# A change to a kernel

A Trainium2 kernel in Tile. Each change is traced through the code before it is run; then its result is given, and at the end why.

## The inputs

From the reference program:

~~~python
D_MODEL = 2048
BATCH = 1
SEQ = 1024
DEPTH = 1
HEAD_DIM = 64
N_Q_HEADS = D_MODEL // 128
N_KV_HEADS = 4
Q_PER_KV = N_Q_HEADS // N_KV_HEADS
ATTN_W = N_Q_HEADS * HEAD_DIM
KV_W = N_KV_HEADS * HEAD_DIM
WINDOW = 128
BLOCK = 128
SSM_W = D_MODEL // 2
GROUP = 16
N_GROUPS = SSM_W // GROUP
STATE = 64
IN_SIZES = (ATTN_W, KV_W, KV_W, ATTN_W, SSM_W, SSM_W, D_MODEL, D_MODEL)
IN_W = sum(IN_SIZES)
NORM_EPS = 1e-6
kernel_name = "hybrid_swa_sink_s5_gated_merge"
_drawn_inputs = setup_inputs
def setup_inputs(seed: int = 0) -> dict:
    key = jax.random.key(seed)
    ks = jax.random.split(key, 20)
    f32 = jnp.float32
    n = jnp.arange(STATE, dtype=f32)
    x = jax.random.normal(ks[0], (BATCH, SEQ, D_MODEL), f32)
    norm_w = 1.0 + 0.02 * jax.random.normal(ks[1], (D_MODEL,), f32)
    w_in = jax.random.normal(ks[2], (D_MODEL, IN_W), f32) * D_MODEL ** -0.5
    q_norm_w = 1.0 + 0.02 * jax.random.normal(ks[3], (HEAD_DIM,), f32)
    k_norm_w = 1.0 + 0.02 * jax.random.normal(ks[4], (HEAD_DIM,), f32)
    sinks = jax.random.normal(ks[5], (N_Q_HEADS,), f32)
    w_attn_proj = jax.random.normal(ks[6], (ATTN_W, D_MODEL), f32) * ATTN_W ** -0.5
    A_re = -0.5 + 0.01 * jax.random.normal(ks[7], (N_GROUPS, STATE), f32)
    A_im = math.pi * n[None, :] + 0.01 * jax.random.normal(ks[8], (N_GROUPS, STATE), f32)
    log_dt = jax.random.uniform(ks[9], (N_GROUPS,), f32, math.log(1e-3), math.log(1e-1))
    b_scale = (2.0 * GROUP) ** -0.5
    B_re = jax.random.normal(ks[10], (N_GROUPS, STATE, GROUP), f32) * b_scale
    B_im = jax.random.normal(ks[11], (N_GROUPS, STATE, GROUP), f32) * b_scale
    c_scale = (2.0 * STATE) ** -0.5
    C_re = jax.random.normal(ks[12], (N_GROUPS, GROUP, STATE), f32) * c_scale
    C_im = jax.random.normal(ks[13], (N_GROUPS, GROUP, STATE), f32) * c_scale
    D_skip = jax.random.normal(ks[14], (N_GROUPS, GROUP), f32)
    w_glu = jax.random.normal(ks[15], (SSM_W, 2 * SSM_W), f32) * SSM_W ** -0.5
    b_glu = 0.01 * jax.random.normal(ks[16], (2 * SSM_W,), f32)
    w_ssm_proj = jax.random.normal(ks[17], (SSM_W, D_MODEL), f32) * SSM_W ** -0.5
    w_out = jax.random.normal(ks[18], (D_MODEL, D_MODEL), f32) * D_MODEL ** -0.5
    return {"x": x, "norm_w": norm_w, "w_in": w_in, "q_norm_w": q_norm_w,
            "k_norm_w": k_norm_w, "sinks": sinks, "w_attn_proj": w_attn_proj,
            "A_re": A_re, "A_im": A_im, "log_dt": log_dt, "B_re": B_re, "B_im": B_im,
            "C_re": C_re, "C_im": C_im, "D_skip": D_skip, "w_glu": w_glu,
            "b_glu": b_glu, "w_ssm_proj": w_ssm_proj, "w_out": w_out}
def setup_inputs(seed=0):
    import zlib
    import numpy as np
    out = dict(_drawn_inputs(seed))
    spreads = {}
    factors = {'norm_w': 8.0,
     'q_norm_w': 8.0,
     'k_norm_w': 8.0,
     'sinks': 120.986,
     'A_re': 64.0,
     'A_im': 64.0,
     'log_dt': 64.0,
     'B_re': 64.0,
     'B_im': 64.0,
     'C_re': 64.0,
     'C_im': 64.0,
     'b_glu': 56.206}
    for name, (base, spread) in spreads.items():
        noise = np.random.default_rng([zlib.crc32(name.encode()), seed]).standard_normal(out[name].shape)
        drawn = base * np.exp(spread * noise) if base else spread * noise
        out[name] = __import__('jax').numpy.asarray(drawn.astype(out[name].dtype))
    for name, factor in factors.items():
        out[name] = (out[name] * factor).astype(out[name].dtype)
    return out
~~~

## The kernel

This version passes the check below. Parts that the changes do not touch are left out, as marked.

~~~python
import math
from contextlib import ExitStack
import numpy as np
import concourse.bass as bass
import concourse.tile as tile
from concourse import mybir
F32 = mybir.dt.float32
F32R = mybir.dt.float32r
I32 = mybir.dt.int32
U32 = mybir.dt.uint32
AF = mybir.ActivationFunctionType
ALU = mybir.AluOpType
AX = mybir.AxisListType
PSUM = bass.MemoryType.PSUM
DRAM = bass.MemoryType.DRAM
D = 2048
T = 1024
TH = 512
KT = 16
KC = 8
NG = 64
GB = 16
NCH = 128
NEG = -1e30
MAGIC = 12582912.0
RSQ = 1597463007.0
def _build(nc, tc, I, OUT, ctx):
    V, S, G, PE = nc.vector, nc.scalar, nc.gpsimd, nc.tensor
    cp = ctx.enter_context(tc.tile_pool(name="c", bufs=1))
    wp = ctx.enter_context(tc.tile_pool(name="w", bufs=2))
    hp = ctx.enter_context(tc.tile_pool(name="h", bufs=16))
    sp = ctx.enter_context(tc.tile_pool(name="s", bufs=3))
    pm = ctx.enter_context(tc.tile_pool(name="pm", bufs=3, space=PSUM))
    dp = ctx.enter_context(tc.tile_pool(name="d", bufs=1, space=DRAM))
# ... lines 35 to 43 stand in the diff
    def const(name, shape, pool=cp):
        t = pool.tile(list(shape), F32, name="c_" + name, bufs=1)
        nc.gpsimd.dma_start(t, I[name])
        return t
    nw = cp.tile([128, KT], F32, name="nw")
    nc.scalar.dma_start(nw, I["nw"])
    def load_const_r(name, shape):
        raw = sp.tile(list(shape), F32, tag="ev", name="cr_" + name)
        nc.gpsimd.dma_start(raw, I[name])
        t = atp.tile(list(shape), F32R, name="c_" + name, bufs=1)
        V.tensor_copy(t, raw)
        return t
    rstd = [cp.tile([128, TH], F32, name=f"rstd{h}") for h in range(2)]
    def split(src, hi, lo, src2=None):
        S.copy(hi, src)
        V.tensor_tensor(lo, src if src2 is None else src2, hi.bitcast(F32), op=ALU.subtract)
    def rsqrt(y, s, t):
        yi = y.bitcast(I32)
        V.tensor_scalar(yi, s.bitcast(I32), 1, None, op0=ALU.logical_shift_right)
        V.tensor_scalar(yi, yi, -1.0, RSQ, op0=ALU.mult, op1=ALU.add)
        for _ in range(3):
            V.tensor_tensor(t, y, y, op=ALU.mult)
            V.scalar_tensor_tensor(t, t, -0.5, s, op0=ALU.mult, op1=ALU.mult)
            V.scalar_tensor_tensor(y, t, 1.5, y, op0=ALU.add, op1=ALU.mult)
    def load_x(kt, h, tag="x", q=None):
        t = sp.tile([128, TH], F32, tag=tag, bufs=2 if tag == "x" else 3, name="x")
        (q or nc.sync).dma_start(t, I["xT"][kt, :, h * TH:(h + 1) * TH])
        return t
    def load_w(src, parts=1, hi=None, lo=None):
        raw = wp.tile([128, KC, 128], F32, tag="raw", name="wraw")
        if hi is None:
            hi = wp.tile([128, KC, 128], F32R, tag="whi", name="whi")
            lo = wp.tile([128, KC, 128], F32R, tag="wlo", name="wlo")
        for i in range(parts):
            k = slice(i * KC // parts, (i + 1) * KC // parts)
            nc.sync.dma_start(raw[:, k], src[:, k])
            split(raw[:, k], hi[:, k], lo[:, k])
        return hi, lo
    def proj(srcs, rh, rl, done=None):
        if done is not None:
            return done
        ps = pm.tile([128, TH], F32, tag="m", name="ps")
        last = len(srcs) * KC - 1
        for ci, src in enumerate(srcs):
            with tc.high_priority():
                hi, lo = load_w(src)
            for kk in range(KC):
                kt = ci * KC + kk
                PE.matmul(ps, hi[:, kk, :], rh[kt], start=(kt == 0), stop=False)
                PE.matmul(ps, hi[:, kk, :], rl[kt], start=False, stop=False)
            for kk in range(KC):
                kt = ci * KC + kk
                PE.matmul(ps, lo[:, kk, :], rh[kt], start=False, stop=(kt == last))
            yield
        return ps
    def win(n):
        return [I["w_in"][n, :, c * KC:(c + 1) * KC, :] for c in range(2)]
    def hT_tiles():
        return ([hp.tile([128, TH], F32R, tag="hh", name="hh") for _ in range(KT)],
                [hp.tile([128, TH], F32R, tag="hl", name="hl") for _ in range(KT)])
    def build_raw(h):
        hh, hl = [], []
        for kt in range(KT):
            x = load_x(kt, h, tag="ld" if kt % 2 else "x")
            a = hp.tile([128, TH], F32R, tag="hh", name="hh")
            b = hp.tile([128, TH], F32R, tag="hl", name="hl")
            S.activation(a, x, AF.Identity, scale=nw[:, kt:kt + 1])
            V.scalar_tensor_tensor(b, x, nw[:, kt:kt + 1], a.bitcast(F32), op0=ALU.mult, op1=ALU.subtract)
            hh.append(a)
            hl.append(b)
        return hh, hl
    def build_h(h):
        hh, hl = [], []
        for kt in range(KT):
            x = load_x(kt, h, tag="ld" if kt % 2 else "x")
            a = hp.tile([128, TH], F32R, tag="hh", name="hh")
            b = hp.tile([128, TH], F32R, tag="hl", name="hl")
            t = sp.tile([128, TH], F32, tag="ev", name="hn")
            V.scalar_tensor_tensor(t, x, nw[:, kt:kt + 1], rstd[h], op0=ALU.mult, op1=ALU.mult)
            split(t, a, b)
            hh.append(a)
            hl.append(b)
        return hh, hl
    def stats_close(h, acc, ps):
        PE.matmul(ps, onesD, acc, start=True, stop=True)
        s = sp.tile([128, TH], F32, tag="ev", name="ms")
        V.tensor_scalar(s, ps, 1e-6, None, op0=ALU.add)
        t = sp.tile([128, TH], F32, tag="ev", name="nt")
        rsqrt(rstd[h], s, t)
    def sigmoids(n0, dst, hh, hl, scale, a, b):
        for n in range(a, b):
            ps = yield from proj(win(n0 + n), hh, hl)
            sg = sp.tile([128, TH], F32, tag="ev", name="sg")
            V.tensor_tensor(sg, ps, scale, op=ALU.mult)
            S.activation(sg, sg, AF.Sigmoid)
            nc.gpsimd.dma_start(dst[n], sg)
    def gate(n0, dst, hh, hl, scale, by=None):
        for n in range(8):
            ps = yield from proj(win(n0 + n), hh, hl)
            sg = sp.tile([128, TH], F32, tag="ev", name="sg")
            x = sp.tile([128, TH], F32, tag="ev", name="gx")
            V.tensor_tensor(x, ps, scale, op=ALU.mult)
            S.activation(sg, x, AF.Sigmoid)
            V.tensor_tensor(sg, x, sg, op=ALU.mult)
            if by is not None:
                o = sp.tile([128, TH], F32, tag="ld", name="go")
                nc.sync.dma_start(o, by[n])
                V.tensor_tensor(sg, sg, o, op=ALU.mult)
            nc.gpsimd.dma_start(dst[n], sg)
    def uproj(h, hh, hl, done=(), early=0):
        for n in range(8):
            ps = yield from proj(win(12 + n), hh, hl, done[n] if n < len(done) else None)
            if n < early:
                raw = b0.tile([128, TH], F32, tag="x0", bufs=10, name="ur")
                S.copy(raw, ps)
                ps = raw
            ut = sp.tile([128, 8, 64], F32, tag="ev", name="ut")
            src = ps.rearrange("p (c j) -> p j c", j=8)
            V.tensor_tensor(ut, src, rstd[h].rearrange("p (c j) -> p j c", j=8), op=ALU.mult)
            nc.gpsimd.dma_start(UD[n, :, :, 64 * h:64 * h + 64].rearrange("j p c -> p j c"), ut)
    b0 = tc.alloc_tile_pool(name="b0", bufs=1)
# ... lines 165 to 180 left out
        a = hp.tile([128, TH], F32R, tag="hh", name="hh")
        b = hp.tile([128, TH], F32R, tag="hl", name="hl")
        S.activation(a, x, AF.Identity, scale=nw[:, kt:kt + 1])
# ... lines 184 to 187 left out
    def first(kt, n):
        hi, lo = w[n, kt // KC]
# ... lines 190 to 205 left out
    bg = const("bg", (128, 16))
    ps = p0.tile([128, TH], F32, tag="st", bufs=2, name="ps_st")
# ... lines 208 to 215 left out
                sq = sp.tile([128, TH], F32, tag="ev", name="sq")
# ... lines 217 to 219 left out
        ps = p0.tile([128, TH], F32, tag="st", bufs=2, name="ps_st")
        stats_close(1, acc, ps)
    KH, KL, VT, QS, RQ = [None] * 2, [None] * 2, [None] * 2, {}, {}
    def evac(ps, out, h):
        V.tensor_tensor(out, ps, rstd[h], op=ALU.mult)
    def squares(xn):
        sq = atp.tile([128, TH], F32, tag="wk", bufs=4, name="qsq")
        S.activation(sq, xn, AF.Square)
        a = atp.tile([128, TH], F32R, tag="wk", bufs=4, name="sqh")
        b = atp.tile([128, TH], F32R, tag="wk", bufs=4, name="sql")
        split(sq, a, b)
        return a, b
    def kvq(h, hh, hl):
        KH[h] = atp.tile([128, 4, TH], F32R, tag="kh", name="kh")
        KL[h] = atp.tile([128, 2, TH], F32R, tag="kl", name="kl")
        VT[h] = atp.tile([128, 4, 4, 128], F32R, tag="vt", name="vt")
        for p in range(2):
            ps = yield from proj(win(p), hh, hl)
# ... lines 238 to 240 left out
            pk = pa.tile([128, TH], F32, tag="aux", name="pk")
            PE.matmul(pk, blk, a, start=True, stop=False)
            PE.matmul(pk, blk, b, start=False, stop=True)
            s = sp.tile([128, TH], F32, tag="ev", name="ks")
            V.tensor_scalar(s, pk, 1e-6, None, op0=ALU.add)
            y = sp.tile([128, TH], F32, tag="ev", name="ky")
            t = sp.tile([128, TH], F32, tag="ev", name="kt")
            rsqrt(y, s, t)
            kk = atp.tile([128, TH], F32, tag="wk", bufs=4, name="kk")
            V.tensor_tensor(kk, kn, y, op=ALU.mult)
            V.tensor_scalar(kk, kk, kw[:, 0:1], None, op0=ALU.mult)
            e, o = KH[h][:, 2 * p, :], KH[h][:, 2 * p + 1, :]
            S.copy(e[0:64], kk[0:64])
            S.copy(e[64:128], kk[0:64])
            S.copy(o[64:128], kk[64:128])
            S.copy(o[0:64], kk[64:128])
            V.tensor_tensor(KL[h][0:64, p, :], kk[0:64], e[0:64].bitcast(F32), op=ALU.subtract)
            V.tensor_tensor(KL[h][64:128, p, :], kk[64:128], o[64:128].bitcast(F32), op=ALU.subtract)
        for p in range(2):
            ps = yield from proj(win(2 + p), hh, hl)
            vn = atp.tile([128, TH], F32, tag="wk", bufs=4, name="vn")
            evac(ps, vn, h)
            pv = pa.tile([128, 4, 128], F32, tag="aux", name="pvt")
            for b in range(4):
                PE.transpose(pv[:, b, :], vn[:, b * 128:(b + 1) * 128], ident)
            pv4 = pv.rearrange("t b (k d) -> t b k d", k=2)
            split(pv4, VT[h][:, :, 2 * p:2 * p + 2, 0:64], VT[h][:, :, 2 * p:2 * p + 2, 64:128])
        for p in range(2):
            for r in range(4):
                ps = yield from proj(win(4 + 4 * p + r), hh, hl)
# ... lines 271 to 273 left out
                if r == 0:
                    pq = pa.tile([128, TH], F32, tag="aux", name="pq")
                c0 = 128 - 2 * r
                PE.matmul(pq, sel[:, c0:c0 + 128], a, start=(r == 0), stop=False)
                PE.matmul(pq, sel[:, c0:c0 + 128], b, start=False, stop=(r == 3))
                e = atp.tile([128, TH], F32R, tag="qs", bufs=10, name="qe")
                o = atp.tile([128, TH], F32R, tag="qs", bufs=10, name="qo")
                S.activation(e[0:64], qn[0:64], AF.Identity, scale=w8[0:64, 0:1])
                S.activation(o[64:128], qn[64:128], AF.Identity, scale=w8[64:128, 0:1])
                V.scalar_tensor_tensor(e[64:128], qn[0:64], w8[0:64, 0:1], e[0:64].bitcast(F32),
                                       op0=ALU.mult, op1=ALU.subtract)
                V.scalar_tensor_tensor(o[0:64], qn[64:128], w8[64:128, 0:1], o[64:128].bitcast(F32),
                                       op0=ALU.mult, op1=ALU.subtract)
                QS[h, p, r, 0], QS[h, p, r, 1] = e, o
            sq = atp.tile([8, TH], F32, tag="rqs", bufs=1, name="rqs")
            S.copy(sq, pq[0:8])
            pt = pa.tile([128, 4, 128], F32, tag="aux", name="prq")
            for b in range(4):
                PE.transpose(pt[:, b, 0:8], sq[:, b * 128:(b + 1) * 128], ident[0:8, 0:8])
            s = atp.tile([128, 4, 8], F32, tag="rs", bufs=2, name="rs")
            V.tensor_scalar(s, pt[:, :, 0:8], 1e-6, None, op0=ALU.add)
            y = atp.tile([128, 4, 8], F32, tag="rq", bufs=4, name="rq")
            t = atp.tile([128, 4, 8], F32, tag="rt", bufs=2, name="rt")
            rsqrt(y, s, t)
            RQ[h, p] = y
    def attention(h):
        for p in range(2):
            for b in range(4):
                ao = atp.tile([128, 4, 128], F32, tag="ao", name="ao")
                for e in range(2):
                    yield from attention_block(h, p, b, e, ao)
                nc.gpsimd.dma_start(
                    AOD[h][4 * p:4 * p + 4, :, b * 128:(b + 1) * 128].rearrange("r c t -> c r t"), ao)
    def attention_block(h, p, b, e, ao):
        kv = 2 * p + e
        prev = (h, b - 1) if b else (h - 1, 3)
# ... lines 310 to 327 stand in the diff
        else:
            S.copy(sc, psc[:, :, 0:128])
        V.copy_predicated(sc, maskq.unsqueeze(1).to_broadcast([128, 4, 128]), psc[:, :, 128:256])
        m4 = atp.tile([128, 4], F32, tag="m4", name="m4")
        V.reduce_max(m4, sc, axis=AX.X)
        rq = RQ[h, p].rearrange("t b (r e) -> t b e r", e=2)[:, b, e, :]
        V.scalar_tensor_tensor(m4, m4, -1.0, rq, op0=ALU.mult, op1=ALU.mult)
        V.tensor_tensor(m4, m4, nsk[:, 4 * kv:4 * kv + 4], op=ALU.min)
        yield
        den = atp.tile([128, 4], F32, tag="den", name="den")
        es = atp.tile([128, 4], F32, tag="es", name="es")
        V.tensor_tensor(es, m4, sk[:, 4 * kv:4 * kv + 4], op=ALU.add)
        for r in range(4):
            S.activation(sc[:, r, :], sc[:, r, :], AF.Exp, bias=m4[:, r:r + 1],
                         scale=RQ[h, p][:, b, 2 * r + e:2 * r + e + 1], accum_out=den[:, r:r + 1])
        S.activation(es, es, AF.Exp)
        V.tensor_tensor(den, den, es, op=ALU.add)
        V.reciprocal(den, den)
        V.tensor_tensor(sc, sc, den.unsqueeze(2).to_broadcast([128, 4, 128]), op=ALU.mult)
        yield
        pt = pa.tile([128, 4, 128], F32, tag="pt", name="pt")
        for r in range(4):
            PE.transpose(pt[:, r, :], sc[:, r, :], ident)
        ph = atp.tile([128, 4, 128], F32R, tag="ph", bufs=1, name="ph")
        pl = atp.tile([128, 4, 128], F32R, tag="pl", bufs=1, name="pl")
        split(pt, ph, pl)
        parts = []
        for m, (hv, bv) in ((mct, (h, b)), (mpt, prev)):
# ... lines 356 to 358 left out
            a = atp.tile([128, 4, 128], F32R, tag="pa", bufs=2, name="pa")
            G.tensor_tensor(a, ph.bitcast(F32), mb, op=ALU.mult)
            c = atp.tile([128, 4, 128], F32R, tag="pb", bufs=2, name="pb")
            G.tensor_tensor(c, pl.bitcast(F32), mb, op=ALU.mult)
            parts.append((VT[hv][:, bv, kv, :], a, c))
        yield
        po = pa.tile([128, TH], F32, tag="pv", name="po")
        for n, (v, a, c) in enumerate(parts):
            PE.matmul(po, v, a, start=(n == 0), stop=False)
        for n, (v, a, c) in enumerate(parts):
            PE.matmul(po, v, c, start=False, stop=(n == len(parts) - 1))
        ol = atp.tile([64, TH], F32, tag="ol", bufs=1, name="ol")
        S.copy(ol, po[64:128])
        V.tensor_tensor(ao[z:z + 64], po[0:64].rearrange("d (r t) -> d r t", r=4),
                        ol.rearrange("d (r t) -> d r t", r=4), op=ALU.add)
        yield
    def ctable(bp, tt, eng, p1, p2, g0, ng):
        shp = [128, ng, 9, 16]
        ct = bp.tile([128, 8, 9, 16], F32, tag="ct", bufs=2, name="ct")
        u = bp.tile([128, 8, 9, 16], F32, tag="ctu", bufs=1, name="ctu")
        c1 = bp.tile([128, ng, 16], F32, tag="c1", bufs=2, name="c1")
        c2 = bp.tile([128, ng, 16], F32, tag="c2", bufs=2, name="c2")
        nc.sync.dma_start(c1, I["sC1"][:, g0:g0 + ng, :])
        nc.sync.dma_start(c2, I["sC2"][:, g0:g0 + ng, :])
        cb = lambda c: c.unsqueeze(2).to_broadcast(shp)
        pb = lambda q: q.rearrange("p k g -> p g k")[:, g0:g0 + ng, :].unsqueeze(3).to_broadcast(shp)
        tt(ct, cb(c1), pb(p1), ALU.mult, eng)
        tt(u, cb(c2), pb(p2), ALU.mult, eng)
        tt(ct, ct, u, ALU.add, eng)
        return ct
    def ssm_prep(bp, pp):
        def tl(shape, tag, bufs=1, dt=F32, name=None):
            return bp.tile(list(shape), dt, tag=tag, bufs=bufs, name=name or tag)
        def tt(o, a, b, op, eng=None):
            (eng or V).tensor_tensor(o, a, b, op=op)
        def ts(o, a, s1, s2=None, op0=ALU.mult, op1=ALU.add):
            if s2 is None:
# ... lines 396 to 400 left out
        mul, add, sub = ALU.mult, ALU.add, ALU.subtract
        N = 128
        tmp = tl((128, 16, N), "tmp")
        ar, ai, ld, t0, t1, t2, t3, dt, mag, th, sn, cs, z, cr, ci = (tmp[:, n, :] for n in range(15))
        for t, n in ((ar, "sAr"), (ai, "sAi"), (ld, "sLd")):
            nc.gpsimd.dma_start(t, I[n])
        b1, b2 = tl((128, NG, 16), "s1", name="b1"), tl((128, NG, 16), "ct", 2, name="b2")
        for t, n in ((b1, "sB1"), (b2, "sB2")):
            nc.gpsimd.dma_start(t, I[n])
# ... lines 410 to 463 left out
        V.tensor_scalar(k1, ti, 1, None, op0=ALU.bitwise_and)
# ... lines 465 to 467 left out
        V.tensor_scalar(k2, ti, 2, None, op0=ALU.bitwise_and)
# ... lines 469 to 471 left out
        V.tensor_scalar(ti, ti, 1, None, op0=ALU.add)
        V.tensor_scalar(k2, ti, 2, None, op0=ALU.bitwise_and)
# ... lines 474 to 476 left out
        pr, pi = tl((128, 9, N), "pr"), tl((128, 9, N), "pi")
# ... lines 478 to 528 left out
        al, be = tl((128, 9, NG), "al"), tl((128, 9, NG), "be")
# ... lines 530 to 547 left out
        for bt in range(4):
            ks = tl((16, GB, 8, 16), "ks")
            for q in range(GB // 8):
                g0 = bt * GB + q * 8
                ct = ctable(bp, tt, V, p1, p2, g0, 8)
                for qq in range(2):
                    pk = pp.tile([128, 4, 128], F32, tag="pa", bufs=2, name="pk")
# ... lines 555 to 564 left out
    def ssm(bp, pp):
        def tl(shape, tag, bufs=1, dt=F32, name=None):
            return bp.tile(list(shape), dt, tag=tag, bufs=bufs, name=name or tag)
# ... lines 568 to 576 left out
        mul, add, sub = ALU.mult, ALU.add, ALU.subtract
        p1, p2, al, be = (tl((128, 9, NG), n) for n in ("p1", "p2", "al", "be"))
        for n, t in enumerate((p1, p2, al, be)):
            nc.sync.dma_start(t, PTD[n])
        for bt in range(4):
            gs = bt * GB
            uq = tl((128, GB, NCH), "uq", 2)
# ... lines 584 to 586 left out
            X = tl((128, GB, NCH + 1), "X", 2)
            V.memset(X[:, :, 0:1], 0.0)
            for q in range(2):
                g0 = gs + q * 8
                w = [tl((128, 8, 64), n, 1) for n in ("pwr", "pwi", "bre", "bim")]
                for n in range(2):
                    for j in range(8):
                        nc.sync.dma_start(w[n][16 * j:16 * j + 16],
                                          PWD[n, 7 - j, g0:g0 + 8, :].unsqueeze(0).to_broadcast([16, 8, 64]))
                for n, nm in ((2, "sBrT"), (3, "sBiT")):
                    nc.sync.dma_start(w[n], I[nm][:, g0:g0 + 8, :])
                bm = tl((128, 8, 2, 64), "bm", 1)
                u = tl((128, 8, 64), "bmu", 1)
                tt(bm[:, :, 0, :], w[0], w[2], mul, G)
                tt(u, w[1], w[3], mul, G)
                tt(bm[:, :, 0, :], bm[:, :, 0, :], u, sub, G)
                tt(bm[:, :, 1, :], w[0], w[3], mul, G)
                tt(u, w[1], w[2], mul, G)
                tt(bm[:, :, 1, :], bm[:, :, 1, :], u, add, G)
                for qq in range(2):
                    px = pp.tile([128, 4, 128], F32, tag="pa", bufs=2, name="px")
                    for g in range(4):
                        gg = qq * 4 + g
                        PE.matmul(px[:, g, :], bm[:, gg, :, :].rearrange("p a b -> p (a b)"),
                                  uq[:, q * 8 + gg, :], start=True, stop=True)
                    S.copy(X[:, q * 8 + qq * 4:q * 8 + qq * 4 + 4, 1:NCH + 1], px)
                yield
            X4 = X[:, :, 1:NCH + 1].rearrange("p g (s k) -> p g s k", k=8)
# ... lines 615 to 627 left out
            for k in range(1, 8):
                bc = lambda x: x[:, 1, gs:gs + GB].unsqueeze(2).to_broadcast([128, GB, 16])
                step(X4[:, :, :, k], X4[:, :, :, k - 1], bc(al), bc(be), (GB, 16))
                yield
            for s in range(1, 16):
                step(X4[:, :, s, 7], X4[:, :, s - 1, 7], al[:, 8, gs:gs + GB], be[:, 8, gs:gs + GB], (GB,))
                if s % 4 == 3:
                    yield
            for q in range(2):
                shp = [128, 8, 15, 7]
                gl = slice(q * 8, q * 8 + 8)
                bc = lambda x: x.rearrange("p k g -> p g k")[:, gs + q * 8:gs + q * 8 + 8, 1:8] \
                    .unsqueeze(2).to_broadcast(shp)
                step(X4[:, gl, 1:16, 0:7], X4[:, gl, 0:15, 7:8].to_broadcast(shp), bc(al), bc(be), shp[1:])
                yield
            tz = tl((128, GB, 128), "tz", 1)
            for j in range(8):
                nc.sync.dma_start(tz[16 * j:16 * j + 16], KD[:, gs:gs + GB, 128 - 16 * j:256 - 16 * j])
            for q in range(2):
                ct = ctable(bp, tt, G, p1, p2, gs + q * 8, 8)
                yt = tl((128, 8, NCH), "yt", 1)
                for qq in range(2):
                    py = pp.tile([128, 4, 128], F32, tag="pb", bufs=2, name="py")
                    for g in range(4):
                        gg = q * 8 + qq * 4 + g
                        PE.matmul(py[:, g, :], tz[:, gg, :], uq[:, gg, :], start=True, stop=False)
                        PE.matmul(py[:, g, :],
                                  ct[:, qq * 4 + g, 1:9, :].rearrange("p k h -> p (k h)"),
                                  X[:, gg, 0:NCH], start=False, stop=True)
# ... lines 657 to 742 stand in the diff
            s[1] += s[2]
            while s[1] >= 1:
                s[1] -= 1
                if next(s[0], sides) is sides:
                    sides.remove(s)
                    break
    def spawn(gen, rate):
        sides.append([gen, 0.0, rate])
    def drain():
        for s in list(sides):
            for _ in s[0]:
                pass
        sides.clear()
    def drive(gen):
        while True:
            try:
                next(gen)
            except StopIteration as e:
                return e.value
            pull()
    spawn(stats1(), 1.0)
    spawn(ssm_prep(b0, p0), 1.0)
    drive(uproj(0, hh0, hl0, done, 4))
    drive(gate(20, ZD[0], hh0, hl0, rstd[0]))
    drain()
    p0.release()
    b0.release()
    atp = tc.alloc_tile_pool(name="at", bufs=2)
    pa = tc.alloc_tile_pool(name="pa", bufs=1, space=PSUM)
# ... lines 772 to 774 left out
    nc.gpsimd.dma_start(maskq, I["maskq"])
    qw = const("qw", (128, 1), atp)
    kw = const("kw", (128, 1), atp)
    sk = const("sk", (128, 16), atp)
    blk = load_const_r("blk", (128, 128))
    sel = load_const_r("sel", (128, 256))
    w8 = atp.tile([128, 1], F32, name="w8", bufs=1)
    V.tensor_scalar(w8, qw, 0.125, None, op0=ALU.mult)
    nsk = atp.tile([128, 16], F32, name="nsk", bufs=1)
    V.tensor_scalar(nsk, sk, -1.0, None, op0=ALU.mult)
    drive(kvq(0, hh0, hl0))
    spawn(attention(0), 2.2)
    hh, hl = build_raw(1)
    drive(uproj(1, hh, hl))
    drive(kvq(1, hh, hl))
# ... lines 790 to 819 stand in the diff
    f = np.float32
    off = np.cumsum([0, 1024, 256, 256, 1024, 1024, 1024, 2048, 2048])
    ar = np.arange
    heads = [4 * (2 * p + e) + r for p in range(2) for r in range(4) for e in range(2)]
    hc = np.concatenate([ar(64 * h, 64 * h + 64) for h in heads])
    uc = ar(1024).reshape(8, 8, 16).transpose(0, 2, 1).reshape(-1)
    cols = np.concatenate([off[1] + ar(256), off[2] + ar(256), off[0] + hc, off[4] + uc,
                           off[5] + ar(1024), off[3] + hc, off[6] + ar(2048), off[7] + ar(2048)])
    def tiles(w):
        k, n = w.shape
        return cc(w.reshape(k // 128, 128, n // 128, 128).transpose(2, 1, 0, 3))
    o = {}
    o["xT"] = cc(A["x"][0].T).reshape(KT, 128, T)
    o["w_in"] = tiles(A["w_in"][:, cols])
    o["w_attn"] = tiles(A["w_attn_proj"][hc])
    o["w_glu"] = tiles(A["w_glu"])
    o["w_ssm"] = tiles(A["w_ssm_proj"])
    o["w_out"] = tiles(A["w_out"])
# ... lines 838 to 841 left out
    o["bg"] = cc(A["b_glu"].reshape(16, 128).T)
# ... lines 843 to 863 left out
def _program(shapes):
    import concourse.bacc as bacc
    nc = bacc.Bacc("TRN2", target_bir_lowering=False, num_devices=1)
    I = {n: nc.dram_tensor(n, s, mybir.dt.from_np(d), kind="ExternalInput").ap() for n, (s, d) in shapes.items()}
    out = nc.dram_tensor("out", (KT, 128, T), F32, kind="ExternalOutput").ap()
    with tile.TileContext(nc, schedule_with_timeline_sim=True) as tc, ExitStack() as ctx:
        _build(nc, tc, I, out, ctx)
    nc.compile()
    return nc
def kernel(**inputs):
    from concourse.bass_utils import run_bass_kernel_spmd
# ... lines 875 to 879 left out
~~~

## The check

Each version is built for the chip and then run in the instruction-level simulator with its race detector on. The run must end, and the outputs must be finite and agree with the reference within bounds. A version can fail by a data race, a semaphore race, a deadlock, NaN or inf, wrong values, a read of memory that it has not written, or a refusal by the build. The simulator fills memory that was never written with NaN and refuses most reads of bytes that still belong to an earlier tile. Tile gives a tile its slot at its first write; tiles of one tag take their slots in the order in which the code first writes them, while other ready work may be reordered; a deadlock over slots is found when the kernel is built.

## Change 1, to the kernel above

~~~diff
--- before.py
+++ after.py
@@ -35,9 +35,15 @@
     AOD = [dp.tile([8, 128, TH], F32, name=f"aod{h}") for h in range(2)]
     AGD = [dp.tile([8, 128, TH], F32, name=f"agd{h}") for h in range(2)]
     ZD = [dp.tile([8, 128, TH], F32, name=f"zd{h}") for h in range(2)]
-    GD = dp.tile([16, 128, TH], F32, name="gd")
+    GD = [dp.tile([16, 128, TH], F32, name=f"gd{h}") for h in range(2)]
+    GSD = [dp.tile([16, 128, TH], F32, name=f"gsd{h}") for h in range(2)]
+    PD = [dp.tile([16, 128, TH], F32, name=f"pd{h}") for h in range(2)]
+    SD = [dp.tile([8, 128, TH], F32, name=f"sd{h}") for h in range(2)]
+    MD = [dp.tile([16, 128, TH], F32, name=f"md{h}") for h in range(2)]
+    CBD = {n: dp.tile([4, k, 128, TH], F32, name="cb" + n) for n, k in (("y", 4), ("a", 4), ("s", 4), ("m", 8))}
+    QD = [dp.tile([8, 128, TH], F32, name=f"qd{n}") for n in range(3)]
     UD = dp.tile([8, 8, 128, NCH], F32, name="ud")
-    YD = dp.tile([NG * 16, 8, NCH], F32, name="yd")
+    YD = dp.tile([2, NG * 16, 8, 64], F32, name="yd")
     PWD = dp.tile([2, 8, NG, 64], F32, name="pwd")
     PTD = dp.tile([4, 128, 9, NG], F32, name="ptd")
     KD = dp.tile([16, NG, 256], F32, name="kd")
@@ -310,18 +316,18 @@
         first = prev[0] < 0
         psc = pa.tile([128, 4, 256], F32, tag="sc", name="psc")
         z = 64 * e
+        spans = [(slice(0, 256), h, slice((b - 1) * 128, (b + 1) * 128))] if b else [(slice(128, 256), h, slice(0, 128))]
+        if not b and not first:
+            spans.append((slice(0, 128), prev[0], slice(384, 512)))
+        qb = [QS[h, p, r, e][:, b * 128:(b + 1) * 128] for r in range(4)]
         for r in range(4):
-            q = QS[h, p, r, e]
-            qb = q[:, b * 128:(b + 1) * 128]
-            if b:
-                spans = [(psc[:, r, :], h, slice((b - 1) * 128, (b + 1) * 128))]
-            else:
-                spans = [(psc[:, r, 128:256], h, slice(0, 128))]
-                if not first:
-                    spans.append((psc[:, r, 0:128], prev[0], slice(384, 512)))
-            for out, hk, ks in spans:
-                PE.matmul(out, qb, KH[hk][:, kv, ks], start=True, stop=False)
-                PE.matmul(out, qb[z:z + 64], KL[hk][z:z + 64, p, ks], start=False, stop=True)
+            for n, (cs, hk, ks) in enumerate(spans):
+                PE.matmul(psc[:, r, cs], qb[r], KH[hk][:, kv, ks], start=(r % 2 == 0 and n == 0), stop=False,
+                          skip_group_check=True)
+        for r in range(4):
+            for n, (cs, hk, ks) in enumerate(spans):
+                PE.matmul(psc[:, r, cs], qb[r][z:z + 64], KL[hk][z:z + 64, p, ks], start=False,
+                          stop=(r % 2 == 1 and n == len(spans) - 1), skip_group_check=True)
         sc = atp.tile([128, 4, 128], F32, tag="scs", name="scs")
         if first:
             V.memset(sc, NEG)
@@ -657,86 +663,278 @@
                     S.activation(yt[:, qq * 4:qq * 4 + 4, :], py, AF.Gelu_apprx_tanh)
                 g0 = gs + q * 8
                 for i in range(8):
-                    nc.sync.dma_start(YD[g0 * 16:(g0 + 8) * 16, i, :].rearrange("(g h) c -> h g c", h=16),
-                                      yt[16 * i:16 * i + 16])
+                    for s in range(2):
+                        nc.sync.dma_start(YD[s, g0 * 16:(g0 + 8) * 16, i, :].rearrange("(g h) c -> h g c", h=16),
+                                          yt[16 * i:16 * i + 16, :, 64 * s:64 * s + 64])
                 yield
-    def g2(name):
-        return gp.tile([128, TH], F32R, tag="g", name=name)
-    def a_tile(h, n, ah, al):
-        o = sp.tile([128, TH], F32, tag="ld", name="ao")
-        nc.sync.dma_start(o, AGD[h][n])
-        if h:
-            w = sp.tile([128, TH], F32, tag="ld", name="ag")
-            nc.sync.dma_start(w, AOD[h][n])
-            V.tensor_tensor(o, o, w, op=ALU.mult)
-        a, b = g2("ah"), g2("al")
-        split(o, a, b)
-        ah.append(a)
-        al.append(b)
-    def y_tile(h, n, yh, yl):
-        y = sp.tile([128, 8, 64], F32, tag="ld", name="y")
-        nc.sync.dma_start(y, YD[n * 128:(n + 1) * 128, :, 64 * h:64 * h + 64])
-        a, b = g2("yh"), g2("yl")
-        S.copy(a.rearrange("p (c i) -> p i c", i=8), y)
-        V.tensor_tensor(b.rearrange("p (c i) -> p i c", i=8), y,
-                        a.bitcast(F32).rearrange("p (c i) -> p i c", i=8), op=ALU.subtract)
-        yh.append(a)
-        yl.append(b)
-    def tail(h, gp, hh, hl, ah, al):
-        part, yh, yl = [], [], []
-        for n in range(16):
-            if h:
-                ps = yield from proj(win(36 + n), hh, hl)
-                sg = sp.tile([128, TH], F32, tag="ev", name="sga")
-                S.activation(sg, ps, AF.Sigmoid)
+    ADD, SUB, MUL = ALU.add, ALU.subtract, ALU.mult
+    IN_G = {4: (1, 6, 2), 8: (1, 5, 4)}
+    def unit(q, nk):
+        p, t = (gp, "g") if q in IN_G[nk] else (hp, "h")
+        return tuple(p.tile([128, TH], F32R, tag=t + x, name=f"q{q}{x}") for x in "hl")
+    def load_ops(ops, src, nk, order):
+        for q in order:
+            ops[q] = []
+            for k in range(nk):
+                t = sp.tile([128, TH], F32, tag="ld", name="op")
+                nc.sync.dma_start(t, src(q, k))
+                a, b = unit(q, nk)
+                split(t, a, b)
+                ops[q].append((a, b))
+                if k % 2:
+                    yield
+    def sums(b11, b12, b21, b22, dst, k, tile):
+        d1, t2, d7, d4 = (tile(n) for n in ("d1", "t2", "d7", "d4"))
+        G.tensor_tensor(d1, b11, b12, op=SUB)
+        G.tensor_tensor(t2, d1, b22, op=ADD)
+        V.tensor_tensor(d7, b12, b22, op=SUB)
+        V.tensor_tensor(d4, b21, t2, op=SUB)
+        for n, t in enumerate((d1, t2, d7, d4)):
+            nc.sync.dma_start(dst[n, k], t)
+    def combos(B, dst, nk):
+        ct = lambda n: cbp.tile([128, TH], F32, tag="cb", bufs=5, name="cb_" + n)
+        for k in range(nk):
+            b = [ct("b") for _ in range(4)]
+            for n, t in enumerate(b):
+                nc.sync.dma_start(t, B(n // 2, n % 2, k))
+            b11, b12, b21, b22 = b
+            d7 = ct("d7")
+            V.tensor_tensor(d7, b12, b22, op=SUB)
+            G.tensor_tensor(b12, b11, b12, op=SUB)
+            G.tensor_tensor(b22, b12, b22, op=ADD)
+            V.tensor_tensor(b21, b21, b22, op=SUB)
+            for n, t in enumerate((b12, b22, d7, b21)):
+                nc.sync.dma_start(dst[n, k], t)
+            yield
+    def source(B, dst):
+        at = {1: (0, 0), 2: (1, 0), 3: (1, 1)}
+        cn = {5: 0, 6: 1, 7: 2, 4: 3}
+        return lambda q, k: B(*at[q], k) if q in at else dst[cn[q], k]
+    ring = [0, 0]
+    def wring():
+        ring[0] += 1
+        p = cbp if ring[0] % 3 == 0 else wp
+        return [p.tile([128, KC, 128], F32R, tag=t, bufs=1 if p is cbp else 2, name=t) for t in ("whi", "wlo")]
+    def rring(src):
+        ring[1] += 1
+        p = cbp if ring[1] % 2 == 0 else wp
+        t = p.tile([128, KC, 128], F32, tag="raw", bufs=2, name="wraw")
+        nc.sync.dma_start(t, src)
+        return t
+    def wsum():
+        return cbp.tile([128, KC, 128], F32, tag="ws", bufs=2, name="ws")
+    def wsplit(src, n=KC):
+        hi, lo = wring()
+        split(src, hi[:, 0:n], lo[:, 0:n])
+        return hi, lo
+    def wadd(o, a, b):
+        G.tensor_tensor(o, a, b, op=ADD)
+    def product(ps, w, c0, rhs, first=True, last=True):
+        hi, lo = w
+        n = len(rhs)
+        for k, (rh, rl) in enumerate(rhs):
+            PE.matmul(ps, hi[:, c0 + k, :], rh, start=(first and k == 0), stop=False, skip_group_check=True)
+            PE.matmul(ps, hi[:, c0 + k, :], rl, start=False, stop=False, skip_group_check=True)
+        for k, (rh, rl) in enumerate(rhs):
+            PE.matmul(ps, lo[:, c0 + k, :], rh, start=False, stop=(last and k == n - 1), skip_group_check=True)
+    def bank(n):
+        p, t = ((pm, "m"), (p3, "n"))[n]
+        return p.tile([128, TH], F32, tag=t, name="ps" + t)
+    def pt(name):
+        return cbp.tile([128, TH], F32, tag="pr", bufs=4, name=name)
+    def et(name):
+        return sp.tile([128, TH], F32, tag="ev", name=name)
+    def ld(src, name):
+        t = sp.tile([128, TH], F32, tag="ld", name=name)
+        nc.sync.dma_start(t, src)
+        return t
+    def four(w, na, nb, ops, use):
+        with tc.high_priority(offset=200):
+            ra, rb = rring(w[na]), rring(w[nb])
+            w1, w2 = wsum(), wsum()
+            t1 = wsplit(ra)
+        x = bank(0)
+        product(x, t1, 0, ops[1])
+        a = pt("qa")
+        S.copy(a, x)
+        yield
+        with tc.high_priority(offset=200):
+            wadd(w1[:, 4:8], rb[:, 0:4], rb[:, 4:8])
+            wadd(w1[:, 0:4], ra[:, 0:4], w1[:, 4:8])
+            t2 = wsplit(w1)
+        y = bank(1)
+        product(y, t2, 0, ops[6])
+        b = pt("qb")
+        V.tensor_tensor(b, a, y, op=SUB)
+        yield
+        product(x, t1, 4, ops[2], first=False)
+        use("11", x, None, None)
+        yield
+        y = bank(1)
+        product(y, t2, 4, ops[5])
+        e = pt("qe")
+        V.tensor_tensor(e, y, b, op=ADD)
+        yield
+        with tc.high_priority(offset=200):
+            wadd(w2[:, 0:4], ra[:, 0:4], rb[:, 0:4])
+            wadd(w2[:, 4:8], ra[:, 4:8], w1[:, 0:4])
+            t3 = wsplit(w2)
+        z = bank(0)
+        product(z, t3, 0, ops[7])
+        use("22", z, SUB, e)
+        yield
+        y = bank(1)
+        product(y, t3, 4, ops[3])
+        use("12", y, ADD, e)
+        yield
+        with tc.high_priority(offset=200):
+            t4 = wsplit(rb[:, 4:8], 4)
+        product(z, t4, 0, ops[4], first=False)
+        use("21", z, SUB, b)
+        yield
+    def glu(j, ops):
+        got = {}
+        def use(at, ps, op, other):
+            h = int(at[1]) - 1
+            if at[0] == "2":
+                t = gp.tile([128, TH], F32, tag="mt", bufs=4, name="sgb")
+                V.tensor_tensor(t, ps, other, op=op)
+                S.activation(t, t, AF.Sigmoid, bias=bg[:, 8 + j:9 + j])
             else:
-                sg = sp.tile([128, TH], F32, tag="x", bufs=2, name="sga")
-                nc.sync.dma_start(sg, GD[n])
-            ps = yield from proj([I["w_attn"][n]], ah, al)
-            t = gp.tile([128, TH], F32, tag="g", name="part")
-            V.tensor_tensor(t, ps, sg, op=ALU.mult)
-            part.append(t)
-            if n >= 8:
-                y_tile(h, n - 8, yh, yl)
-        sh, sl = [], []
-        for n in range(8):
-            ps = yield from proj([I["w_glu"][8 + n]], yh, yl)
-            sg = sp.tile([128, TH], F32, tag="ev", name="sgb")
-            S.activation(sg, ps, AF.Sigmoid, bias=bg[:, 8 + n:9 + n])
-            ps = yield from proj([I["w_glu"][n]], yh, yl)
-            V.scalar_tensor_tensor(sg, ps, bg[:, n:n + 1], sg, op0=ALU.add, op1=ALU.mult)
-            z = sp.tile([128, TH], F32, tag="ld", name="z")
-            nc.sync.dma_start(z, ZD[h][n])
-            V.tensor_tensor(sg, sg, z, op=ALU.mult)
-            a, b = g2("sh"), g2("sl")
-            split(sg, a, b)
-            sh.append(a)
-            sl.append(b)
-        mh, ml = [], []
-        for n in range(16):
-            ps = yield from proj(win(52 + n), hh, hl)
-            sg = sp.tile([128, TH], F32, tag="ev", name="sgs")
-            if h:
-                S.activation(sg, ps, AF.Sigmoid)
+                t = gp.tile([128, TH], F32, tag="mt", bufs=4, name="ga")
+                if op is None:
+                    S.activation(t, ps, AF.Identity, bias=bg[:, j:j + 1])
+                else:
+                    V.scalar_tensor_tensor(t, ps, bg[:, j:j + 1], other, op0=ADD, op1=op)
+            got[at] = t
+            if len(got) >= 2 and ("1" + at[1]) in got and ("2" + at[1]) in got:
+                g, s = got["1" + at[1]], got["2" + at[1]]
+                z = ld(ZD[h][j], "z")
+                V.tensor_tensor(g, g, s, op=MUL)
+                o = et("s")
+                G.tensor_tensor(o.rearrange("p (c i) -> p i c", i=8), g.rearrange("p (i c) -> p i c", i=8),
+                                z.rearrange("p (c i) -> p i c", i=8), op=MUL)
+                nc.sync.dma_start(SD[h][j], o)
+        yield from four(I["w_glu"], j, 8 + j, ops, use)
+    def att_out(j, ops):
+        def use(at, ps, op, other):
+            h, n = int(at[1]) - 1, j + 8 * (int(at[0]) - 1)
+            g = ld(GD[h][n], "sga")
+            if op is not None:
+                t = et("ya")
+                V.tensor_tensor(t, ps, other, op=op)
+                G.tensor_tensor(t, t, g, op=MUL)
             else:
-                V.tensor_tensor(sg, ps, rstd[0], op=ALU.mult)
-                S.activation(sg, sg, AF.Sigmoid)
-            ps = yield from proj([I["w_ssm"][n]], sh, sl)
-            V.tensor_tensor(sg, ps, sg, op=ALU.mult)
-            V.tensor_tensor(sg, sg, part[n], op=ALU.add)
-            a, b = g2("mh"), g2("ml")
-            split(sg, a, b)
-            mh.append(a)
-            ml.append(b)
-        return mh, ml
-    def outp(h, mh, ml, ahead=None):
-        for n in range(16):
-            if ahead and 4 <= n < 12:
-                a_tile(1, n - 4, *ahead)
-            ps = yield from proj([I["w_out"][n, :, c * KC:(c + 1) * KC, :] for c in range(2)], mh, ml)
-            x = load_x(n, h, tag="ld")
-            V.tensor_tensor(x, ps, x, op=ALU.add)
-            nc.sync.dma_start(OUT[n, :, h * TH:(h + 1) * TH], x)
+                t = et("ya")
+                V.tensor_tensor(t, ps, g, op=MUL)
+            nc.sync.dma_start(PD[h][n], t)
+        yield from four(I["w_attn"], j, 8 + j, ops, use)
+    def ssm_out(j, ops):
+        got = {}
+        def use(at, ps, op, other):
+            h, n = int(at[1]) - 1, j + 8 * (int(at[0]) - 1)
+            g = ld(GSD[h][n], "sgs")
+            t = gp.tile([128, TH], F32, tag="mt", bufs=4, name="mt")
+            if op is not None:
+                V.tensor_tensor(t, ps, other, op=op)
+                V.tensor_tensor(t, t, g, op=MUL)
+            else:
+                V.tensor_tensor(t, ps, g, op=MUL)
+            p = ld(PD[h][n], "pa")
+            G.tensor_tensor(t, t, p, op=ADD)
+            got[at] = t
+            if at != "12":
+                nc.sync.dma_start(MD[h][n], t)
+            if len(got) == 4:
+                d7 = et("d7")
+                m11, m12, m21, m22 = (got[k] for k in ("11", "12", "21", "22"))
+                V.tensor_tensor(d7, m12, m22, op=SUB)
+                G.tensor_tensor(m12, m11, m12, op=SUB)
+                G.tensor_tensor(m22, m12, m22, op=ADD)
+                V.tensor_tensor(m21, m21, m22, op=SUB)
+                for i, v in enumerate((m12, m22, d7, m21)):
+                    nc.sync.dma_start(CBD["m"][i, j], v)
+        yield from four(I["w_ssm"], j, 8 + j, ops, use)
+    def wout(n, c):
+        return I["w_out"][n, :, c * KC:(c + 1) * KC, :]
+    def finish_out(ps, op, other, n, h):
+        x = ld(I["xT"][n, :, h * TH:(h + 1) * TH], "x")
+        if op is not None:
+            t = et("o")
+            V.tensor_tensor(t, ps, other, op=op)
+            G.tensor_tensor(x, t, x, op=ADD)
+        else:
+            V.tensor_tensor(x, ps, x, op=ADD)
+        nc.sync.dma_start(OUT[n, :, h * TH:(h + 1) * TH], x)
+    def out1(ops):
+        for i in range(0, 8, 2):
+            xs, w2 = [], []
+            for j in (i, i + 1):
+                with tc.high_priority(offset=200):
+                    t = wsplit(rring(wout(j, 0)))
+                x = bank(0)
+                product(x, t, 0, ops[1])
+                a = pt("qa")
+                S.copy(a, x)
+                nc.sync.dma_start(QD[0][j], a)
+                xs.append(x)
+                yield
+            for j, x in zip((i, i + 1), xs):
+                with tc.high_priority(offset=200):
+                    t = wsplit(rring(wout(j, 1)))
+                product(x, t, 0, ops[2], first=False)
+                finish_out(x, None, None, j, 0)
+                yield
+    def out2(ops):
+        for j in range(8):
+            a = ld(QD[0][j], "qa")
+            with tc.high_priority(offset=200):
+                r1, r2, r3 = rring(wout(8 + j, 0)), rring(wout(8 + j, 1)), rring(wout(j, 0))
+                w1, w2 = wsum(), wsum()
+                wadd(w1, r1, r2)
+                wadd(w2, r3, w1)
+                t = wsplit(w2)
+            y = bank(1)
+            product(y, t, 0, ops[6])
+            b = pt("qb")
+            V.tensor_tensor(b, a, y, op=SUB)
+            nc.sync.dma_start(QD[1][j], b)
+            yield
+            with tc.high_priority(offset=200):
+                t = wsplit(w1)
+            y = bank(1)
+            product(y, t, 0, ops[5])
+            e = pt("qe")
+            V.tensor_tensor(e, y, b, op=ADD)
+            nc.sync.dma_start(QD[2][j], e)
+            yield
+    def out3(ops):
+        for j in range(8):
+            e = ld(QD[2][j], "qe")
+            with tc.high_priority(offset=200):
+                r1, r2 = rring(wout(j, 0)), rring(wout(8 + j, 0))
+                w1, w2 = wsum(), wsum()
+                wadd(w1, r1, r2)
+                r3, r4 = rring(wout(8 + j, 1)), rring(wout(j, 1))
+                t = wsplit(w1)
+            z = bank(0)
+            product(z, t, 0, ops[7])
+            finish_out(z, SUB, e, 8 + j, 1)
+            yield
+            with tc.high_priority(offset=200):
+                wadd(w2, r3, r4)
+                wadd(w2, w2, w1)
+                t = wsplit(w2)
+            y = bank(1)
+            product(y, t, 0, ops[3])
+            finish_out(y, ADD, e, j, 1)
+            yield
+            with tc.high_priority(offset=200):
+                t = wsplit(r3)
+            b = ld(QD[1][j], "qb")
+            product(z, t, 0, ops[4], first=False)
+            finish_out(z, SUB, b, 8 + j, 0)
+            yield
     sides = []
     def pull():
         for s in list(sides):
@@ -790,30 +988,58 @@
     drain()
     spawn(attention(1), 2.2)
     drive(gate(20, ZD[1], hh, hl, rstd[1]))
-    drive(gate(28, AGD[1], hh, hl, rstd[1]))
+    drive(sigmoids(36, GD[1], hh, hl, rstd[1], 0, 8))
     drain()
     pa.release()
     atp.release()
-    hh, hl = build_raw(0)
     bp = tc.alloc_tile_pool(name="b", bufs=1)
     pp = tc.alloc_tile_pool(name="pp", bufs=1, space=PSUM)
-    spawn(ssm(bp, pp), 1.8)
+    spawn(ssm(bp, pp), 0.8)
+    drive(sigmoids(36, GD[1], hh, hl, rstd[1], 8, 16))
+    drive(gate(28, AGD[1], hh, hl, rstd[1], AOD[1]))
+    drive(sigmoids(52, GSD[1], hh, hl, rstd[1], 0, 16))
+    hh, hl = build_raw(0)
     drive(gate(28, AGD[0], hh, hl, rstd[0], AOD[0]))
-    drive(sigmoids(36, GD, hh, hl, rstd[0], 0, 12))
+    drive(sigmoids(36, GD[0], hh, hl, rstd[0], 0, 16))
     drain()
     pp.release()
     bp.release()
-    gp = ctx.enter_context(tc.tile_pool(name="g", bufs=49))
-    ah, al = [], []
-    for n in range(8):
-        a_tile(0, n, ah, al)
-    drive(sigmoids(36, GD, hh, hl, rstd[0], 12, 16))
-    mh, ml = drive(tail(0, gp, hh, hl, ah, al))
-    hh, hl = build_h(1)
-    ah, al = [], []
-    drive(outp(0, mh, ml, (ah, al)))
-    mh, ml = drive(tail(1, gp, hh, hl, ah, al))
-    drive(outp(1, mh, ml))
+    cbp = ctx.enter_context(tc.tile_pool(name="cb", bufs=1))
+    gp = ctx.enter_context(tc.tile_pool(name="g", bufs=12))
+    p3 = ctx.enter_context(tc.tile_pool(name="p3", bufs=5, space=PSUM))
+    By = lambda i, h, k: YD[h, (4 * i + k) * 128:(4 * i + k + 1) * 128].rearrange("p i c -> p (i c)")
+    Ba = lambda i, h, k: AGD[h][4 * i + k]
+    Bs = lambda i, h, k: SD[h][4 * i + k]
+    Bm = lambda i, h, k: MD[h][8 * i + k]
+    ORDER = (1, 6, 2, 5, 7, 3, 4)
+    oy, oa, os_, om = {}, {}, {}, {}
+    spawn(combos(By, CBD["y"], 4), 0.5)
+    drive(sigmoids(52, GSD[0], hh, hl, rstd[0], 0, 8))
+    drain()
+    spawn(load_ops(oy, source(By, CBD["y"]), 4, ORDER), 0.5)
+    spawn(combos(Ba, CBD["a"], 4), 0.3)
+    drive(sigmoids(52, GSD[0], hh, hl, rstd[0], 8, 16))
+    drain()
+    def stage(f, ops, nxt=None):
+        for j in range(8):
+            if j == 7 and nxt is not None:
+                spawn(nxt, 2.0)
+            drive(f(j, ops))
+    stage(glu, oy, load_ops(oa, source(Ba, CBD["a"]), 4, ORDER))
+    drain()
+    spawn(combos(Bs, CBD["s"], 4), 0.2)
+    stage(att_out, oa, load_ops(os_, source(Bs, CBD["s"]), 4, ORDER))
+    drain()
+    sm = source(Bm, CBD["m"])
+    stage(ssm_out, os_, load_ops(om, sm, 8, (1, 2)))
+    drain()
+    spawn(load_ops(om, sm, 8, (6, 5)), 0.5)
+    drive(out1(om))
+    drain()
+    spawn(load_ops(om, sm, 8, (7, 3, 4)), 0.8)
+    drive(out2(om))
+    drain()
+    drive(out3(om))
 def _layout(inputs):
     A = {k: np.asarray(v) for k, v in inputs.items()}
     cc = np.ascontiguousarray
~~~

### Trace

1. Hunks in order.
   - DRAM tiles: `GD` becomes a list; `GSD`, `PD`, `SD`, `MD`, `CBD`, `QD` are added; `YD` becomes `[2, NG*16, 8, 64]`.
   - Attention scores: the `psc` matmuls are regrouped, with `start` once per bank.
   - SSM store: `yt` is split over two time halves of `YD`.
   - `tail`, `outp`, `a_tile`, `y_tile` go. In come a seven-product block scheme (`four`, `out1` to `out3`), operand loaders (`load_ops`, `combos`, `source`), weight rings and epilogues (tags `cb`, `raw`, `whi`, `wlo`, `ws`, `pr`, `gh`, `gl`, `mt`, PSUM tag `n`).
   - Driver: sigmoids and gates are reordered, then staged products with side generators.

2. Attention banks. `psc` is [128,4,256] fp32, 4 KiB, so r=0,1 share one bank and r=2,3 the next. Does dropping `start` for r=1 add onto stale data? `start=(r % 2 == 0 and n == 0)` at r=0 clears the whole bank's written bits (the Trainium skill's PSUM page: the zero region is the full 2 KiB bank over the written quadrants). r=1 and the second span therefore overwrite, and the later `KL` matmuls add. When `first` holds, columns 0:128 stay unwritten; the printed `V.memset(sc, NEG)` and the read of `psc[:, :, 128:256]` avoid them.

3. `YD`. Rows g*16+h, index i, 64 columns c per half s; `yt[..., 64*s:64*s+64]` fits. `By` gives [128, 512] in (i c) order. `glu` puts it back in (c i) order in `o`, matching `ZD`. The matmul treats columns independently and both halves share one order, so combining halves is consistent.

4. Algebra of `four`. With A11, A12 in `ra` and A21, A22 in `rb`, `combos` stores b11-b12, b11-b12+b22, b12-b22 and b21-b11+b12-b22 at 0..3. `cn` maps 5, 6, 7, 4 to them.
   - `b` = P1-P6 and `e` = P5+P1-P6.
   - "22": P7-e = A21 b12 + A22 b22.
   - "12": (all four A) b22 + e = A11 b12 + A12 b22.
   - "21": P7 + A22 d4 - b = A21 b11 + A22 b21.
   
   All agree. `out1` to `out3` form the same sums from `wout(j,0)`, `wout(j,1)`, `wout(8+j,0)`, `wout(8+j,1)`.

5. Space and engines. `cb`: whi+wlo 8, raw 8, ws 8, pr 8, cb 10 KiB, making 42. `gp`: gh+gl 48, mt 8, making 56. The sum of 98 KiB equals the removed 49 tiles of 2 KiB. PSUM: `pm` 3 banks plus `p3` 5 gives 8, after `pp` is released. The GpSimd operands (`wadd`, `t`, `g`, `o`) are all SBUF. Accumulating into `x` or `z` after a read uses `first=False`, and each tile owns its bank, so the bits remain set.

6. Slots of the rings. `wring` rotates over two `wp` slots and one `cbp` slot; `t4` takes the slot of `t1`, whose last product precedes it in the code. `ws`: `w1` and `w2` end inside the same `four`. `mt` has 4: `ssm_out` holds all four to the end of j and releases them before j+1 writes.

7. Operand slots, first load. `load_ops(oy)` at rate 0.5 over 16 pulls makes 8 advances: q=1, 6, 2 fill the 12 `gh` slots, then q=5 starts on `hh` at pull 14 while `hh` is still read by the last projection. Can that stall the projection? Its matmuls need `raw`, `whi`, `m` and `ev`, never `ld`, `hh` or `cb`, so they can run ahead of the held split and free the slots. No cycle.

8. Operand slots between stages. `stage` spawns the next loader at j=7 with rate 2.0. For nk=4 each pull loads one q: after yield 1 q=1, after yield 2 q=6, then 2, 5, 7, 3, 4. `four` consumes them in just that order, so every slot's last reader is already issued.

9. Who writes the sources before those loads? For `oa`, `AGD` and `CBD["a"]` are complete after `drain()`. For `os_`, `SD` is complete after `glu`; `combos(Bs)` at 0.2 over 49 pulls before j=7 finishes its four k values. Good for these two.

10. The third stage is different: `stage(ssm_out, os_, load_ops(om, sm, 8, (1, 2)))`. The source of q=1 is `Bm(0, 0, k)` = `MD[0][k]`, k=0..7. Its writer is `use("11", ...)` inside `ssm_out(j)`: h=0, n=j, `nc.sync.dma_start(MD[h][n], t)`. So `MD[0][7]` is written only during j=7, the trip during which the loader already runs. Which comes first in the code?

11. Trip j=7 by hand. `spawn(nxt, 2.0)`, then `drive`.
    - `four` runs to yield 1 (after `S.copy(a, x)`); the pull makes two advances: `MD[0][0..1]`, `MD[0][2..3]`, since `if k % 2: yield`.
    - `four` runs to yield 2 (after `b`); the pull makes two advances: `MD[0][4..5]`, `MD[0][6..7]`.
    - Only then does `four` issue `product(x, t1, 4, ...)` and `use("11", x, None, None)`, which writes `MD[0][7]` before yield 3.
    
    Thus `nc.sync.dma_start(t, src(q, k))` for k=7 is traced ahead of the only write of those bytes.

12. Can anything close it? Dependencies follow traced order, so the later store becomes a write after read and waits for the load; it cannot supply the value. `MD` is one allocation per half with no earlier pass over row 7. `drain()` after the stage does not reload. The fault holds on every schedule.

13. The same for q=2: `MD[0][8+k]`. Pull 3 loads rows 8..11 and pull 4 rows 12..15, while row 15 is written by `use("21")` just before yield 7. A second unwritten read. The rows 0..6 and 8..14 come from earlier trips and are sound.

14. Later loads: q=6, 5 and 7, 3, 4 are spawned after `drain()`, when `CBD["m"]` and the rows of `MD[1]` that q=3 reads are complete. In `out1`, q=5 k=4 arrives at pull 14, after the last `ops[1]` product, so its slots are free. These hold.

15. Weighing: the algebra, space, banks and slots close. The certain fault is the prefetch of `MD[0][7]`, then `MD[0][15]`, before their only writes. The DRAM there is never written, thus NaN fill, which would spread through `split` and `out1` into the output. The first thing met is the read itself, so the forecast is a read of unwritten memory, with NaN as the other face of the same fault.

Verdict before the run: it reads memory that it has not written, or goes out of bounds (chance of passing: 4 in 100).

### Result

The version deadlocked.

~~~text
DeadlockException: Deadlock detected!
Tile q3h_18896 (needed by I-18898, InstTensorCopy from kernel.py::64) is waiting for a slot of tag 'hh' of pool 'h' (bufs=16); all of that tag's slots are held by q6h_18004, q6h_18010, q6h_18084, q6h_18090, q6h_18164, q6h_18170, q6h_18244, q6h_18250, q7h_18652, q7h_18658, q7h_18708, q7h_18714, q7h_18752, q7h_18758, q7h_18808, q7h_18814.
Tile op_18944 (needed by I-18945, InstDMACopy from kernel.py::680) is waiting for a slot of tag 'ld' of pool 's' (bufs=3); all of that tag's slots are held by op_18894, op_18900, op_18938.
Tile whi_19339 (needed by I-19341, InstTensorCopy from kernel.py::64) is waiting for a slot of tag 'whi' (without tag= or offset=, a tile's tag is its name) of pool 'cb' (bufs=1); all of that tag's slots are held by whi_19194.
Tile wraw_19456 (needed by I-19457, InstDMACopy from kernel.py::722) is waiting for a slot of tag 'raw' of pool 'w' (bufs=2); all of that tag's slots are held by wraw_19335, wraw_19449.
Tile psn_19198 (needed by I-19199, InstMatmult from kernel.py::736) is waiting for a slot of tag 'n' of pool 'p3' (bufs=5); all of that tag's slots are held by psn_18966, psn_19010, psn_19066, psn_19098, psn_19154.
Tile ws_19453 (needed by I-19455, InstTensorTensor from kernel.py::731) is waiting for a slot of tag 'ws' (without tag= or offset=, a tile's tag is its name) of pool 'cb' (bufs=2); all of that tag's slots are held by ws_19332, ws_19333.
Tile wraw_19572 (needed by I-19573, InstDMACopy from kernel.py::722) is waiting for a slot of tag 'raw' of pool 'cb' (bufs=2); all of that tag's slots are held by wraw_19451, wraw_19458.
Tile whi_19376 (needed by I-19378, InstTensorCopy from kernel.py::64) is waiting for a slot of tag 'whi' (without tag= or offset=, a tile's tag is its name) of pool 'w' (bufs=2); all of that tag's slots are held by whi_19250, whi_19294.
If the tiles on a line above must be live at the same time, raise bufs= for their tag or give some of them another tag.
[cut]
~~~

## Trying a fix

The message, cut at its end, says `q3h_18896` waits for an `hh` slot, all 16 being held by eight `q6h` and eight `q7h` tiles, and `op_18944` for an `ld` slot, all three being held by earlier `op` tiles. At rate 0.8 `load_ops` takes its fifth advance, the first for q=3, at pull 7 of `out2`. Its splits need `q6h` slots, read until `product(y, t, 0, ops[6])` of j=7, before pull 15. The loaded `op` tiles keep `ld`, so a later `a = ld(QD[0][j], "qa")` cannot start, and `out2` never reaches j=7. The change's spawn at 0.8 set this off. A repair must trace q=3 after that product; slowing this spawn suffices. Steps 10 to 13 hold too: the (1, 2) loader must follow the `MD[0]` stores.

~~~diff
--- before.py
+++ after.py
@@ -1032,10 +1032,11 @@
     drain()
     sm = source(Bm, CBD["m"])
-    stage(ssm_out, os_, load_ops(om, sm, 8, (1, 2)))
+    stage(ssm_out, os_)
+    spawn(load_ops(om, sm, 8, (1, 2)), 1.0)
     drain()
     spawn(load_ops(om, sm, 8, (6, 5)), 0.5)
     drive(out1(om))
     drain()
-    spawn(load_ops(om, sm, 8, (7, 3, 4)), 0.8)
+    spawn(load_ops(om, sm, 8, (7, 3, 4)), 0.3)
     drive(out2(om))
     drain()
~~~

`out2` makes 16 pulls; 0.3 gives four advances, exactly q=7, which takes the slots of q=2. `drain()` then traces q=3 and q=4 after every reader of q=6 and q=5. The (1, 2) loader is drained after all `MD[0]` stores, so rows 7 and 15 are written. No tile or byte is added. The build had not finished scheduling `out3`, where a slot or group fault could still hide, but its `ld`, `raw` and `ws` counts close by hand. Chance of passing: 84 in 100.

The patched version passed the check.

The run confirms that the version builds and passes with both hunks; it was not run on a chip, and neither hunk was tested alone. The 0.3 rate cures the deadlock and moves the code's loads of q=3 and q=4 behind all of `out2`. The other hunk cures the early reads and moves the whole (1, 2) loader behind `ssm_out` in the code. Tile may still reorder such loads where they are ready. "A repair must trace q=3 after that product" is false: a tag of its own for `op` would also break this cycle, if its bytes fit. "must follow the `MD[0]` stores" required only the k=7 loads of q=1 and q=2 to move, since the rows of the other loads were stored in earlier trips.

## Why change 1 failed

The rule that decides it comes from the check's text on slots: tiles of one tag are first written in code order, and a load whose split waits for a consumer's last read keeps its staging slot. Once such loads fill every slot of the tag, the consumer must not need a further tile of that tag before that read. Before the change `a_tile` also staged through `ld` beside `outp`, but its 16 tiles and the 32 of `mh` and `ml` fit the 49 slots of `g`, so its splits waited for no later trip.

On a chip. The build stops while the instructions are being ordered, so no program exists and nothing reaches a chip.

The trace in hindsight. Step 14 failed: for q=7, 3, 4 it checked only that the sources were complete ("These hold"), and counted slots only for q=5. Running `out2` as step 11 ran `ssm_out` would have put q=3 at pull 7, with `ops[6]` still needed for four more trips. Step 7 had asked the right question and closed it with "never `ld`", which suits that projection but not `out2`. Step 8 checked the order of consumption for nk=4 only.

Steps 10 to 13 recount correctly: `MD[0][7]` and `MD[0][15]` are loaded before their only writes. No run showed that fault, because the build stopped first. The patched version lacks it, since it spawns the (1, 2) loader after `stage(ssm_out, os_)`. Step 15's statement that the slots close is false for the same reason as step 14, and it ranked this read first, although a slot deadlock is found at build.

To carry over. When a prefetch runs beside a consumer, find the load that must wait for the consumer's last read, then check whether the staging tile it holds shares a tag with anything the consumer first writes afterwards and needs before that last read, and whether the held loads fill all the slots of that tag.
